# A change to a kernel

A Trainium2 kernel in raw Bass. Each change is traced through the code before it is run; then its result is given, and at the end why.

## The inputs

From the reference program:

~~~python
D_MODEL = 1024
BATCH = 1
SEQ = 2048
DEPTH = 1
DEC_BATCH = 8
DEC_SEQ = 4
PAST_LEN = 8192
PAGE_SIZE = 128
PLE_DIM = 256
EPS = 1e-6
A_HEADS = 4
A_DQK = 128
A_DV = 256
A_QK = A_HEADS * A_DQK
A_WIDTH = A_HEADS * A_DV
CONV_W = 4
CHUNK = 64
FORGET_BIAS = 3.0
B_HEADS = 8
B_KV = 2
B_HD = 128
B_WIDTH = B_HEADS * B_HD
IDX_HEADS = 8
IDX_DIM = 64
TOPK_MAX = 256
Q_BLOCK = 128
IN_SPLITS = (
    ('a_q', A_QK), ('a_k', A_QK), ('a_v', A_WIDTH), ('a_i', A_HEADS), ('a_f', A_HEADS),
    ('a_o', A_WIDTH), ('a_z', A_WIDTH),
    ('b_q', B_WIDTH), ('b_k', B_KV * B_HD), ('b_v', B_KV * B_HD), ('b_iq', IDX_HEADS * IDX_DIM),
    ('b_ik', IDX_DIM), ('b_iw', IDX_HEADS), ('b_z', B_WIDTH),
    ('g_a', D_MODEL), ('g_b', D_MODEL),
)
IN_COLS = sum(n for _, n in IN_SPLITS)
kernel_name = 'hybrid_mlstm_dsa_parallel_decode_step'
~~~

The reference program's inputs, by name, type and shape:

~~~text
x_prompt: float32 [1, 2048, 1024]
x_sample: float32 [8, 4, 1024]
cache_k: float32 [1, 640, 128, 2, 128]
cache_v: float32 [1, 640, 128, 2, 128]
cache_idx_k: float32 [1, 640, 128, 64]
page_table: int32 [8, 64]
state_C: float32 [1, 8, 4, 256, 128]
state_n: float32 [1, 8, 4, 128]
state_m: float32 [1, 8, 4]
state_conv: float32 [1, 8, 3, 1024]
p_prompt: float32 [1, 1, 2048, 256]
p_sample: float32 [1, 8, 4, 256]
w_in: float32 [1, 1024, 9296]
conv_w: float32 [1, 4, 1024]
conv_b: float32 [1, 1024]
if_bias: float32 [1, 8]
norm_a: float32 [1, 1024]
w_a_proj: float32 [1, 1024, 1024]
w_b_proj: float32 [1, 1024, 1024]
w_out: float32 [1, 1024, 1024]
norm_pre: float32 [1, 1024]
norm_post: float32 [1, 1024]
w_ple: float32 [1, 256, 1024]
w_ple_gate: float32 [1, 1024, 1024]
~~~

## The kernel

This version passes the check below. Parts that the changes do not touch are left out, as marked.

~~~python
import math
from contextlib import ExitStack
import concourse.bass as bass
from concourse import mybir
F32 = mybir.dt.float32
BF16 = mybir.dt.bfloat16
I32 = mybir.dt.int32
U32 = mybir.dt.uint32
ALU = mybir.AluOpType
ACT = mybir.ActivationFunctionType
AX_X = mybir.AxisListType.X
P = 128
D = 1024
KT = D // P
SEQ = 2048
NB = SEQ // P
DB, DT = 8, 4
SR = DB * DT
# ... lines 19 to 21 left out
GW = ROWS // G
# ... lines 23 to 25 left out
IH, ID = 8, 64
TOPK = 256
PAST = 8192
PAGE = 128
PAGES = PAST // PAGE
# ... lines 31 to 46 left out
G_AO, G_AZ, G_BZ, G_GA, G_GB, G_ALL = 0, 8, 16, 24, 32, 40
# ... lines 48 to 50 left out
def phase_semaphores(nc, ctx, phase):
    taken = []
    def free():
        nc.clear_and_free_semaphores(taken)
        nc.all_engine_barrier()
    ctx.callback(free)
    def sem(name):
        taken.append(nc.alloc_semaphore(f"{phase}_{name}"))
        return taken[-1]
    return sem
def norm_phase(nc, c, d):
    with ExitStack() as ctx:
        sb = lambda name, shape, dt=F32: ctx.enter_context(nc.sbuf_tensor(name, shape, dt))
        sem = phase_semaphores(nc, ctx, "norm")
# ... lines 65 to 159 left out
                ins = nc.tensor.transpose(cps[:, t, :], sconv[:, t * P:(t + 1) * P], c["ident"][0:24, 0:24])
# ... lines 161 to 172 left out
def transposed_projection_phase(nc, c, d):
    with ExitStack() as ctx:
        sb = lambda name, shape, dt=F32: ctx.enter_context(nc.sbuf_tensor(name, shape, dt))
        sem = phase_semaphores(nc, ctx, "transposed_projection")
# ... lines 177 to 189 left out
        pt = ctx.enter_context(nc.psum_tensor("pt", [P, 3, 512], F32))
# ... lines 191 to 194 left out
        stored = [sem(f"stored{p}") for p in range(2)]
# ... lines 196 to 200 left out
        load_scores, move_candidates, count_pages, begin_take, take, finish_take, keep, turn_rows = sample_selection(
            nc, c, d, lambda name, shape, dt=F32: sb("ss_" + name, shape, dt), sem, pt[:, 2, :])
# ... lines 203 to 296 left out
                ins = nc.tensor.transpose(pt[0:35, t // 4, (t % 4) * P:(t % 4 + 1) * P], raw35[:, t, :], c["ident"][:, :])
# ... lines 298 to 385 left out
    for pair in range(len(TURN_PAIRS)):
# ... lines 387 to 390 left out
def projection_schedule(blocks):
    index = [[("piece", t, h2, lo, width) for h2 in range(IH // 2) for lo, width in pieces((b + 1) * P, 512)]
# ... lines 393 to 410 left out
def row_projection_and_topk_phase(nc, c, d):
    with ExitStack() as ctx:
        sb = lambda name, shape, dt=F32: ctx.enter_context(nc.sbuf_tensor(name, shape, dt))
        sem = phase_semaphores(nc, ctx, "row_projection_and_topk")
        iq = [sb(f"iq{p}", [P, 4, P]) for p in range(2)]
        relu = [sb(f"relu{p}", [P, 2, 512]) for p in range(2)]
# ... lines 417 to 466 left out
        def _(sp):
# ... lines 468 to 473 left out
            for n in range(3):
                for m in range(NT):
# ... lines 476 to 481 left out
                    if n == 0:
                        for name, lo in (("k", 0), ("v", 256)):
                            dst = d[f"o_{name}_sample"].rearrange("a b t k e -> (a b t) (k e)") if m == NB else \
# ... lines 485 to 495 left out
            for pair in range(NPAIR):
                dst = d["gt"][2 * pair:2 * pair + 2, :, :].rearrange("t p s -> p t s")
# ... lines 498 to 510 left out
        def _(pe):
            piece = 0
            for kind, n, *step in schedule:
# ... lines 514 to 550 left out
                else:
                    pair, gp = divmod(n, 2)
# ... lines 553 to 561 left out
                    for k in range(4):
                        lo, hi = k, 4 + k
# ... lines 564 to 574 left out
        def _(act):
# ... lines 576 to 583 left out
            for kind, n, *step in schedule:
# ... lines 585 to 606 left out
                if kind == "row":
# ... lines 608 to 611 left out
                    dst = st_av[0:rows, slot, :] if n else st_kv[0:rows, slot, :]
# ... lines 613 to 620 left out
                else:
# ... lines 622 to 632 left out
                    dst = (o[:, 0, :], o[:, 1, :], extra[0][:, :], o[:, 2, :], o[:, 3, :], extra[1][:, :], extra[0][:, :])[m]
                    nc.scalar.copy(dst, src).then_inc(row_out, 1)
        @block.gpsimd
        def _(pool):
# ... lines 637 to 658 left out
            for kind, n, *step in schedule:
# ... lines 660 to 695 left out
                dst = sc[:, lo:lo + width]
# ... lines 697 to 746 left out
def gate_phase(nc, c, d):
    with ExitStack() as ctx:
        sb = lambda name, shape, dt=F32: ctx.enter_context(nc.sbuf_tensor(name, shape, dt))
        sem = phase_semaphores(nc, ctx, "gate")
# ... lines 751 to 761 left out
        out, loaded = sem("m_stored"), sem("loaded")
# ... lines 763 to 821 left out
                    ins = nc.tensor.transpose(pz[:, x, n, :], src[0:4, n * P:(n + 1) * P], c["ident"][0:4, 0:4])
# ... lines 823 to 826 left out
                    ins = nc.tensor.matmul(pb[:, x, h * NB:(h + 1) * NB], c["sel"][:, h, :], src[0:4, P - 1:SEQ:P],
                                           start=True, stop=True)
# ... lines 829 to 840 left out
class Steps:
    def __init__(self, sem, *names):
        self.sem, self.names, self.done = sem, list(names), 0
        assert len(set(names)) == len(names), "a step's name is used twice"
    def __getitem__(self, name):
        return self.names.index(name) + 1
    def step(self, name):
        assert self.names[self.done] == name, (self.names[self.done], name)
        self.done += 1
        return 1
# ... lines 851 to 857 left out
    step = FIRST_SAMPLE_STEP
# ... lines 859 to 904 left out
def prompt_mixing_phase(nc, c, d, first, load_first, inputs, load_inputs, load_memory):
    with ExitStack() as ctx:
        sb = lambda name, shape, dt=F32: ctx.enter_context(nc.sbuf_tensor("mix_" + name, shape, dt))
        sem = phase_semaphores(nc, ctx, "prompt_mixing")
# ... lines 909 to 915 left out
        def part(room, key, *shape):
            lo = used.get(key, 0)
# ... lines 918 to 956 left out
        turned, bank_free = sem("turned"), [sem(f"bank_free{x}") for x in range(2)]
# ... lines 958 to 987 left out
        def _(sp):
            def load_m(i):
# ... lines 990 to 993 left out
                for dst, src in ((aqk[p][:, :, :, :], d["qt"][0:8, :, rows].rearrange("(a t) p q -> p a t q", a=2)),
                                 (av[p][:, :, 0:DV], d["r"][rows, 0:D].rearrange("q (h e) -> q h e", h=AH)),
                                 (gb[p][:, :, :], d["g_scr"][0:1, :, rows].to_broadcast([P, AH, P]))):
                    sp.dma_start(dst, src).then_inc(m_loaded[p], 16)
            def load_a(i):
# ... lines 999 to 1001 left out
                for dst, src in ((bq[p][:, :, :], d["qt"][T_BQ:T_BK, :, rows].rearrange("t p q -> p t q")),
                                 (mk[p][:, 0:(i + 1) * P], d["mask"][i, :, 0:(i + 1) * P])):
                    sp.dma_start(dst, src).then_inc(a_loaded[p], 16)
# ... lines 1005 to 1026 left out
        def _(pool):
# ... lines 1028 to 1030 left out
            def mask_decay(i):
                p = i % 2
                pool.wait_ge(m_loaded[p], 48 * (i // 2 + 1))
                nc.gpsimd.tensor_tensor(gb[p][:, :, :], gb[p][:, :, :],
                                        c["future"][:, :].unsqueeze(1).to_broadcast([P, AH, P]), ALU.add).then_inc(gb_ready, 1)
            def gather(j):
# ... lines 1037 to 1041 left out
                for half in range(2):
                    pool.indirect_dma_start(out=kvg[j % KS][:, half, :], out_offset=None,
                                            in_=d[cache].rearrange("a n s k e -> (a n s) (k e)"),
                                            in_offset=bass.IndirectOffsetOnAxis(ap=c["rowid"][:, half, r:r + 1], axis=0)
# ... lines 1046 to 1079 left out
        def _(pe):
# ... lines 1081 to 1092 left out
            for e in events:
# ... lines 1094 to 1104 left out
                elif kind == "T":
                    hd = e[2]
                    pe.wait_ge(normed, BH * i + hd + 1)
                    for q in range(key_groups(i)):
# ... lines 1109 to 1111 left out
                        ins.then_inc(turned, 1)
# ... lines 1113 to 1132 left out
                elif kind == "C":
                    pe.wait_ge(s_kT, i + 1)
                    pe.wait_ge(s_window, i + 1)
                    lo = P - 4 - 4 * i
# ... lines 1137 to 1170 left out
                elif kind == "M1":
# ... lines 1172 to 1179 left out
                    ins.then_inc(turned, 1)
# ... lines 1181 to 1212 left out
            turn(pb[0:4, 0:P], cT[:, :, DV], c["ident"][:, :]).then_inc(last_t, 1)
        def copy_groups(act, i, hd):
            for q in range(key_groups(i)):
                n = bank_no[("T", i, hd, q)]
                act.wait_ge(turned, n + 1)
# ... lines 1218 to 1222 left out
        def copy_k(act, i):
            n = bank_no[("M1", i)]
            act.wait_ge(turned, n + 1)
# ... lines 1226 to 1231 left out
        def _(act):
            for e in events:
# ... lines 1234 to 1243 left out
                elif kind == "O":
# ... lines 1245 to 1249 left out
                    nc.scalar.copy(oT[n % 2][:, :, :], po[:, :].rearrange("p (g q) -> p g q", g=4)).then_inc(oT_ready, 1)
                elif kind == "K":
# ... lines 1252 to 1254 left out
                    nc.scalar.copy(skT[p], pb[:, :].rearrange("p (k s) -> p k s", k=KV)).then_inc(s_kT, 1)
# ... lines 1256 to 1260 left out
                elif kind == "V":
                    act.wait_ge(v_mm, i + 1)
                    nc.scalar.copy(soT[:, :, i], pb[:, p * BH:(p + 1) * BH]).then_inc(v_out, 1)
# ... lines 1264 to 1296 left out
            nc.scalar.copy(dmat[0:4, 0, 0:P], pb[0:4, 0:P]).then_inc(last_out, 1)
        @block.vector
        def _(dve):
# ... lines 1300 to 1315 left out
            for e in events:
                kind, i, p = e[0], e[1], e[1] % 2
                if kind == "S":
                    hd = e[2]
                    b = (BH * i + hd) % AHEAD
                    for q, (lo, width) in enumerate(pieces((i + 1) * P)):
                        s = slot_filled(dve, (*e, q))
                        if q == 0:
                            dve.wait_ge(a_loaded[p], 32 * (i // 2 + 1))
                            if BH * i + hd >= AHEAD:
                                j, hp = divmod(BH * i + hd - AHEAD, BH)
                                dve.wait_ge(turned, bank_no[("T", j, hp, key_groups(j) - 1)] + 1)
# ... lines 1328 to 1345 left out
                elif kind == "C":
                    dve.wait_ge(s_score, i + 1)
                    bank = pb[:, :].rearrange("p (k s) -> p k s", k=KV)
                    other = sx[:, :, 0:TOPK] if i else c["sbias"][:, 0:TOPK].unsqueeze(1).to_broadcast([P, KV, TOPK])
# ... lines 1350 to 1354 left out
                elif kind == "W" and i == 0:
                    dve.wait_ge(st.sem, st["new"])
                    nc.vector.tensor_tensor(sx[:, :, TOPK:TOPK + SR], pb[:, 0:KV * SR].rearrange("p (k s) -> p k s", k=KV),
                                            c["sbias"][:, TOPK:TOPK + SR].unsqueeze(1).to_broadcast([P, KV, SR]), ALU.add
# ... lines 1359 to 1361 left out
                    nc.vector.reduce_max(stat[:, 0, :], sx[:, :, :], AX_X).then_inc(sv.sem, sv.step("max"))
# ... lines 1363 to 1411 left out
                elif kind == "Y":
                    dve.wait_ge(rms_ready, i + 1)
                    link(nc.vector.reciprocal(den[:, 0, :], den[:, 1, :]))
                    link(nc.vector.tensor_tensor(den[:, 0, :], den[:, 0, :], den[:, 2, :], ALU.mult))
                    if i:
                        dve.wait_ge(ya_stored, 16 * i)
# ... lines 1418 to 1461 stand in the diff
            nc.scalar.activation(junk[:, :], x[:, :], ACT.Square, accum_out=stat[:, 0:1]).then_inc(squared, 1)
# ... lines 1463 to 1470 stand in the diff
            dve.wait_ge(rooted, 1)
            nc.vector.reciprocal(stat[:, 2:3], stat[:, 1:2]).then_inc(rstd_ready, 1)
            dve.wait_ge(rstd_ready, 1)
            nc.vector.tensor_scalar(xs[:, :], x[:, :], stat[:, 2:3], None, ALU.mult).then_inc(scaled, 1)
            dve.wait_ge(turned, 1)
# ... lines 1476 to 1484 stand in the diff
            pe.wait_ge(scaled, 1)
            for k in range(KT):
                ins = nc.tensor.transpose(px[:, k, :], xs[:, k * P:(k + 1) * P], c["ident"][0:SR, 0:SR])
            ins.then_inc(turned, 1)
            pe.wait_ge(xT_ready, 1)
            pe.wait_ge(w_loaded, 32)
            for t, cols in enumerate((P, P, P, P, ID)):
                for k in range(KT):
                    ins = nc.tensor.matmul(pq[0:cols, t, :], w[:, k, t * P:t * P + cols], xT[:, k, :],
                                           start=k == 0, stop=k == KT - 1)
            ins.then_inc(multiplied, 1)
# ... lines 1496 to 1517 stand in the diff
        score = [sb(f"score{p}", [36, SB_COLS]) for p in range(2)]
        later = sb("later", [36, DT])
        pt = ps("pt", [P, 2, 512])
        p1 = ps("p1", [P, 2, 512])
# ... lines 1522 to 1530 stand in the diff
        new_mm, new_relu, new_sum, new_out = sem("new_mm"), sem("new_relu"), sem("new_sum"), sem("new_out")
        NG = PAGE // 2 // 8
        def copy_keys(eng, copy, half, n):
            eng.wait_ge(pages_t, n + 1)
            if n >= 2:
                eng.wait_ge(heads_mm, 2 * (n - 1))
            copy(keys[n % 2][:, 4 * half:4 * half + 4, :],
# ... lines 1538 to 1566 stand in the diff
                sp.wait_ge(new_out, q + 1)
                for b in range(2):
                    row = (2 * q + b) * DT
                    for s in range(4):
                        sp.dma_start(d["ss_scr"][s, row:row + DT, :],
                                     score[q % 2][32 * b:32 * b + DT, s * SEG:(s + 1) * SEG]).then_inc(stored[q % 2], 16)
            for p in range(2):
# ... lines 1574 to 1601 stand in the diff
                    n = 2 * q + b
                    if n:
                        pe.wait_ge(new_relu, n)
                    nc.tensor.matmul(pn[0:32, 0:DT], iqd[0:64, n, 0, :, :].rearrange("p h t -> p (h t)"),
                                     ik[:, n * DT:(n + 1) * DT], start=True, stop=True).then_inc(new_mm, 1)
# ... lines 1607 to 1613 stand in the diff
                        if n:
                            pe.wait_ge(keys_out[half], n)
                        for k in range(4):
                            kp = 8 * g + 4 * half + k
                            ins = nc.tensor.transpose(pt[:, half, k * P:(k + 1) * P], pages[q % 2][:, kp * P:(kp + 1) * P],
                                                      c["ident"][:, :])
                    ins.then_inc(pages_t, 1)
                def total(g):
# ... lines 1622 to 1631 stand in the diff
                    for e in range(2):
                        pe.wait_ge(keys_out[e], n + 1)
                    for b in range(2):
                        if n:
                            pe.wait_ge(relu_ready[b], n)
                        nc.tensor.matmul(p1[0:64, b, :], iqd[:, 2 * q + b, :, :, :].rearrange("p e h t -> p (e h t)"),
                                         keys[n % 2][:, :, 64 * b:64 * b + 64], start=True, stop=True).then_inc(heads_mm, 1)
                    if g + 1 < NG:
                        turn(g + 1)
# ... lines 1641 to 1647 stand in the diff
                    if q >= 2:
                        act.wait_ge(new_sum, q - 1)
                    nc.scalar.activation(rnew[q % 2][64 * b:64 * b + 32, :], pn[0:32, 0:DT], ACT.Relu,
                                         scale=float(ID) ** -0.5).then_inc(new_relu, 1)
                copy_keys(act, nc.scalar.copy, 0, NG * q)
                for g in range(NG):
# ... lines 1654 to 1660 stand in the diff
                        copy_keys(act, nc.scalar.copy, 0, n + 1)
# ... lines 1662 to 1686 stand in the diff
                    dve.wait_ge(stored[q % 2], 16 * 8 * (q // 2))
                nc.vector.tensor_tensor(score[q % 2][:, PAST:SB_COLS], pn2[0:36, 0:DT], later[:, :], ALU.add).then_inc(new_out, 1)
                copy_keys(dve, nc.vector.tensor_copy, 1, NG * q)
                for g in range(NG):
# ... lines 1691 to 1697 stand in the diff
                        copy_keys(dve, nc.vector.tensor_copy, 1, n + 1)
                    copy_scores(dve, nc.vector.tensor_copy, 1, n)
ONE = 32
def sample_selection(nc, c, d, sb, sem, bank):
    score = sb("score", [P, SEG])
    val = sb("val", [P, TOPK])
    idx = sb("idx", [P, TOPK], U32)
# ... lines 1705 to 1710 left out
    pint = sb("pint", [SR, 2, TOPK], I32)
    pfl = sb("pfl", [SR, 2, TOPK])
    ptab = sb("ptab", [SR, PAGES], I32)
# ... lines 1714 to 1722 left out
    loaded, moved, chain = sem("loaded"), sem("moved"), sem("chain")
    merged_ready, turned, copied, iota_ready, select_done = sem("merged_ready"), sem("turned"), sem("copied"), sem("iota_ready"), sem("select_done")
# ... lines 1725 to 1729 left out
    def load(sp):
        sp.dma_start(score[:, :], d["ss_scr"].rearrange("s r k -> (s r) k")).then_inc(loaded, 16)
        for b in range(DB):
            sp.dma_start(ptab[DT * b:DT * b + DT, :], d["page_table"][b:b + 1, :].to_broadcast([DT, PAGES])).then_inc(loaded, 16)
# ... lines 1734 to 1740 left out
    def begin(dve):
        for s in range(4):
            nc.vector.memset(segb[32 * s:32 * s + 32, :], float(s * SEG + 1))
        dve.wait_ge(iota_ready, 1)
        link(nc.vector.tensor_copy(iota[:, :], pint[:, 0, 0:PAGES]))
        dve.wait_ge(loaded, 16 * (1 + DB))
        link(nc.vector.tensor_copy(ptf[:, :], ptab[:, :]))
# ... lines 1748 to 1788 left out
        nc.vector.tensor_copy(expand[:, :, :], c["ident"][0:SR, 0:SR].unsqueeze(2).to_broadcast([SR, SR, 4])
                              ).then_inc(select_done, 1)
    def keep(dve):
        dve.wait_ge(turned, 2)
        nc.vector.tensor_copy(c["rowid"][:, :, :], bank[:, 0:2 * SR].rearrange("p (a r) -> p a r", a=2)).then_inc(copied, 1)
        nc.vector.tensor_copy(c["sbias"][:, :], bank[:, 2 * SR:3 * SR + TOPK]).then_inc(copied, 1)
    def turn(pe):
        pe.wait_ge(select_done, 1)
        for a in range(2):
            ins = nc.tensor.transpose(bank[:, a * SR:(a + 1) * SR], phys[:, a * P:(a + 1) * P], c["ident"][0:SR, 0:SR])
        ins.then_inc(turned, 1)
        nc.tensor.matmul(bank[:, 2 * SR:3 * SR + TOPK], expand[:, :, :].rearrange("p r g -> p (r g)"), bias[:, :],
                         start=True, stop=True).then_inc(turned, 1)
    return load, move, count, begin, take, finish, keep, turn
MEMORY_INPUTS = 16 * (4 + 2 * DB)
def sample_memory_inputs(nc, c, d, ctx):
    sb = lambda name, shape, dt=F32: ctx.enter_context(nc.sbuf_tensor("sm_" + name, shape, dt))
    sem = phase_semaphores(nc, ctx, "sample_memory_inputs")
    C = sb("C", [P, DB, AH, 2, P])
# ... lines 1808 to 1813 left out
    loaded, c_loaded = sem("loaded"), sem("c_loaded")
    def load(sp):
        sp.dma_start(qk[:, :, :, :], d["qt"][0:8, :, SEQ:ROWS].rearrange("(a t) p s -> p a t s", a=2)).then_inc(loaded, 16)
        sp.dma_start(vr[:, :, :].rearrange("p h e -> p (h e)"), d["r"][SEQ:ROWS, 0:D]).then_inc(loaded, 16)
        sp.dma_start(m0[:, :], d["state_m"][0].rearrange("b h -> h b")).then_inc(loaded, 16)
        sp.dma_start(n8[:, :, :].rearrange("p h e -> p (h e)"), d["state_n"][0].rearrange("b h e -> b (h e)")).then_inc(loaded, 16)
        for b in range(DB):
            rows = slice(DT * b, DT * b + DT)
            sp.dma_start(m0r[rows, :], d["state_m"][0, b:b + 1, :].to_broadcast([DT, AH])).then_inc(loaded, 16)
            sp.dma_start(nr[rows, :, :].rearrange("p h e -> p (h e)"),
                         d["state_n"][0, b:b + 1].rearrange("b h e -> b (h e)").to_broadcast([DT, AH * P])).then_inc(loaded, 16)
# ... lines 1825 to 1828 left out
def sample_memory_phase(nc, c, d, inputs):
    with ExitStack() as ctx:
        sb = lambda name, shape, dt=F32: ctx.enter_context(nc.sbuf_tensor("sm_" + name, shape, dt))
        sem = phase_semaphores(nc, ctx, "sample_memory")
# ... lines 1833 to 1861 left out
        C, qk, vr, m0, m0r, nr, n8, loaded, c_loaded = inputs
        stored = sem("stored")
        g = Steps(sem("pool_steps"), "qz0", "fut0", "fut1", "fut2", "ones")
        v = Steps(sem("vector_steps"), "last", "bm", "m", "b", "g", "row", "gl", "wi0", "em0", "ws0", "wpr0",
                  "wpx", "wpb", "kwz", "qz", "sd", "qn", "qnr", "hh", "den0", "den1", "den2", "den3", "den4", "rden",
                  "decay", "n0", "n1", "rms", "rr", "ya")
        a = Steps(sem("scalar_steps"), "wi", "em", "ws", "wpr", "dm", "kw", "q", "inter", "sq", "rt")
        t = Steps(sem("tensor_steps"), "rows", "last", "dm", "kq", "wpb", "intra", "inter", "n8")
# ... lines 1870 to 1873 left out
        def _(sp):
            sp.wait_ge(v.sem, v["b"])
            sp.dma_start(d["o_m_sample"][0].rearrange("b h -> h b"), mt[:, DT - 1:SR:DT]).then_inc(stored, 16)
            sp.wait_ge(v.sem, v["n1"])
            sp.dma_start(d["o_n_sample"][0].rearrange("b h e -> b (h e)"), n8[:, :, :].rearrange("p h e -> p (h e)")).then_inc(stored, 16)
            sp.wait_ge(v.sem, v["ya"])
            sp.dma_start(d["y"][SEQ:ROWS, 0:D], ya[:, :, :].rearrange("p h e -> p (h e)")).then_inc(stored, 16)
            for hh in range(AH):
                sp.wait_ge(upd_done, 4 * (hh + 1))
                for x in range(2):
                    sp.dma_start(d["o_C_sample"][0, :, hh, x * P:(x + 1) * P, :].rearrange("b p e -> p b e"), C[:, :, hh, x, :]
                                 ).then_inc(stored, 16)
            sp.wait_ge(stored, 16 * (3 + 2 * AH))
# ... lines 1887 to 1898 left out
        def _(dve):
            def step(ins, name):
                ins.then_inc(v.sem, v.step(name))
                dve.wait_ge(v.sem, v[name])
            nc.vector.memset(one4[:, :], 1.0)
            id32 = c["ident"][0:SR, 0:SR].rearrange("p (b t) -> p b t", t=DT)
            step(nc.vector.tensor_copy(last[:, :, :], id32[:, :, DT - 1:DT].to_broadcast([SR, DB, DT])), "last")
            step(nc.vector.reduce_sum(bm[:, :], id32, AX_X), "bm")
            dve.wait_ge(loaded, MEMORY_INPUTS)
# ... lines 1908 to 1977 left out
        def _(act):
            def step(ins, name):
                ins.then_inc(a.sem, a.step(name))
# ... lines 1981 to 1993 left out
            for n in range(AH * DB):
# ... lines 1995 to 1997 left out
                nc.scalar.copy(cT[n % 2][:, :, :], pc[n % 2][:, 0:2 * P].rearrange("p (x e) -> p x e", x=2)).then_inc(c_out, 1)
# ... lines 1999 to 2014 left out
                ins = nc.tensor.transpose(pa[0:SR, 4 * x:4 * x + 4], src[:, :], c["ident"][0:4, 0:4])
# ... lines 2016 to 2023 left out
                nc.tensor.matmul(o, c["sel"][:, hh, 0:SR], gt[:, :], start=True, stop=False)
                nc.tensor.matmul(o, c["ident"][0:SR, 0:SR], fut[:, :, :].rearrange("p b t -> p (b t)"), start=False, stop=True)
# ... lines 2026 to 2031 left out
                    ins = nc.tensor.transpose(pn[0:SR, x, hh * P:(hh + 1) * P], qk[:, 1 - x, hh, :], c["ident"][:, :])
# ... lines 2033 to 2047 left out
                    ins = nc.tensor.transpose(pc[n % 2][:, x * P:(x + 1) * P], C[:, n % DB, n // DB, x, :], c["ident"][:, :])
# ... lines 2049 to 2069 left out
def first_weights(nc, c, d, ctx):
    sem = phase_semaphores(nc, ctx, "first_weights")
# ... lines 2072 to 2081 left out
def turn_piece(t):
    g, i = divmod(t, PIECES)
    lo = g * GW + i * P
# ... lines 2085 to 2099 left out
def output_phase(nc, c, d, first):
    with ExitStack() as ctx:
        sb = lambda name, shape, dt=F32: ctx.enter_context(nc.sbuf_tensor("out_" + name, shape, dt))
        sem = phase_semaphores(nc, ctx, "output")
        w1, na, wa_loaded = first
        w2 = sb("w2", [P, KT, D])
# ... lines 2106 to 2134 left out
        turned, yT_ready, prod_mm, evac, gate_step, added = (
            sem(n) for n in ("turned", "yT_ready", "prod_mm", "evac", "gate_step", "added"))
# ... lines 2137 to 2145 left out
        def _(sp):
            def load_piece(t):
                _, lo, w, _ = turn_piece(t)
                s = t % 2
                if t >= 2:
                    sp.wait_ge(turned, t - 1)
                sp.dma_start(yin[s][0:w, :], d["y"][lo:lo + w, :]).then_inc(y_loaded[s], 16)
# ... lines 2153 to 2162 left out
            def load_zb(g, half):
                if g or half:
                    sp.wait_ge(yb_ready, 2 * g + half)
                lo = G_BZ + KT // 2 * half
# ... lines 2167 to 2182 left out
            sp.dma_start(w2[:, :, :], d["w_b_proj"].rearrange("a (k p) n -> (a p) k n", p=P)).then_inc(wb_loaded, 16)
# ... lines 2184 to 2194 left out
            sp.dma_start(npost[:, :], d["norm_post"][0:1, :].to_broadcast([P, D])).then_inc(npost_loaded, 16)
# ... lines 2196 to 2199 left out
            sp.dma_start(w2[:, :, :], d["w_ple_gate"].rearrange("a (k p) n -> (a p) k n", p=P)).then_inc(wg_loaded, 16)
# ... lines 2201 to 2206 left out
        def _(pool):
            for kind, e, *_ in events:
# ... lines 2209 to 2216 left out
                elif kind == "unit":
                    q, m = divmod(e, KT)
                    g, branch = divmod(q, 2)
                    if branch:
                        dst = mT[:, m, g * GW:(g + 1) * GW]
                        pool.wait_ge(evac, e + 1)
                        nc.gpsimd.tensor_tensor(dst, dst, part[m % 2][:, :], ALU.add).then_inc(added, 1)
            for n in range(NT):
                pool.wait_ge(y_ready, n + 1)
                dst = d["y_sample"].rearrange("b t c -> (b t) c") if n == NB else \
                    d["y_prompt"].rearrange("a (n q) c -> (a n) q c", q=P)[n]
                pool.dma_start(dst, x[n % 3][0:tile_rows(n), :]).then_inc(x_stored[n % 3], 16)
        @block.tensor
        def _(pe):
            for kind, e, *_ in events:
                if kind == "turn":
# ... lines 2233 to 2239 left out
                    ins.then_inc(turned, 1)
# ... lines 2241 to 2275 left out
            for n in range(NT):
# ... lines 2277 to 2302 left out
                product(U[3], lambda k: xT[:, k, 0:rows], w2, rows).then_inc(gate_mm, 1)
# ... lines 2304 to 2307 left out
        def _(act):
# ... lines 2309 to 2364 left out
            for n in range(NT):
# ... lines 2366 to 2374 left out
                dst, src = turned_half(0, rows)
                nc.scalar.copy(dst, src).then_inc(xT_a, 1)
# ... lines 2377 to 2384 left out
        def _(dve):
            for kind, e, *half in events:
                if kind == "turn":
                    g, _, w, off = turn_piece(e)
                    dve.wait_ge(turned, e + 1)
# ... lines 2390 to 2406 left out
                else:
# ... lines 2408 to 2414 left out
                    dst = part[m % 2][:, :] if branch else mT[:, m, g * GW:(g + 1) * GW]
                    nc.vector.tensor_tensor(dst, U[e % 4 // 2][:, e % 2, 0:GW], gm[e % 4][:, :], ALU.mult).then_inc(evac, 1)
# ... lines 2417 to 2431 left out
            for n in range(NT):
# ... lines 2433 to 2436 left out
                dst, src = turned_half(1, rows)
                nc.vector.tensor_copy(dst, src).then_inc(xT_v, 1)
# ... lines 2439 to 2445 left out
                nc.vector.tensor_tensor(x[n % 3][0:rows, :], x[n % 3][0:rows, :], sg2[0:rows, :], ALU.add).then_inc(y_ready, 1)
def allocate(nc, d):
    t = lambda name, shape, dt=F32: nc.dram_tensor(name, shape, dt, kind="Internal").ap()
    d["qt"] = t("qt_scr", (T_ALL, P, ROWS))
    d["r"] = t("r_scr", (ROWS, RCOLS))
    d["gt"] = t("gt_scr", (G_ALL, P, ROWS))
    d["y"] = t("y_scr", (ROWS, D))
# ... lines 2453 to 2463 stand in the diff
    with ExitStack() as top:
        top.enter_context(nc.allow_non_contiguous_dma(reason="a few small vectors are loaded by column"))
        c = {}
        def sb(name, shape, dt=F32):
            c[name] = top.enter_context(nc.sbuf_tensor(name, shape, dt))
        sb("ident", [P, P])
# ... lines 2470 to 2477 stand in the diff
            sbp("ikT", [P, ROWS])
            sbp("sm", [P, NT, 72])
            sbp("xnT", [P, KT, ROWS])
            with ExitStack() as turned:
                c["us"] = turned.enter_context(nc.sbuf_tensor("us", [P, KT, DB, 7], F32))
                norm_phase(nc, c, d)
                transposed_projection_phase(nc, c, d)
            row_projection_and_topk_phase(nc, c, d)
        def sbt(name, shape, dt=F32, ctx=top):
            c[name] = ctx.enter_context(nc.sbuf_tensor(name, shape, dt))
        sbt("sel", [4, 4, P])
# ... lines 2489 to 2491 left out
        with ExitStack() as ahead:
            inputs, load_inputs, load_memory = sample_memory_inputs(nc, c, d, ahead)
            with ExitStack() as mixing:
# ... lines 2495 to 2497 left out
                with ExitStack() as gates:
# ... lines 2499 to 2503 left out
INS = ["x_prompt", "x_sample", "cache_k", "cache_v", "cache_idx_k", "page_table", "state_C", "state_n", "state_m",
       "state_conv", "p_prompt", "p_sample", "w_in", "conv_w", "conv_b", "if_bias", "norm_a", "w_a_proj",
       "w_b_proj", "w_out", "norm_pre", "norm_post", "w_ple", "w_ple_gate"]
OUTS = [("y_prompt", (1, SEQ, D)), ("y_sample", (DB, DT, D)),
        ("o_k_prompt", (1, 1, SEQ, KV, HD)), ("o_v_prompt", (1, 1, SEQ, KV, HD)), ("o_ik_prompt", (1, 1, SEQ, ID)),
        ("o_C_prompt", (1, 1, AH, DV, DQK)), ("o_n_prompt", (1, 1, AH, DQK)), ("o_m_prompt", (1, 1, AH)),
        ("o_conv_prompt", (1, 1, 3, D)),
        ("o_k_sample", (1, DB, DT, KV, HD)), ("o_v_sample", (1, DB, DT, KV, HD)), ("o_ik_sample", (1, DB, DT, ID)),
        ("o_C_sample", (1, DB, AH, DV, DQK)), ("o_n_sample", (1, DB, AH, DQK)), ("o_m_sample", (1, DB, AH)),
        ("o_conv_sample", (1, DB, 3, D))]
def kernel(**inputs):
# ... lines 2515 to 2520 left out
    for name in INS:
        a = _np.ascontiguousarray(inputs[name])
        arrays[f"in_{name}"] = a
        d[name] = nc.dram_tensor(f"in_{name}", a.shape, _mybir.dt.from_np(a.dtype), kind="ExternalInput").ap()
    for name, shape in OUTS:
        d[name] = nc.dram_tensor(f"out_{name}", shape, F32, kind="ExternalOutput").ap()
# ... lines 2527 to 2529 left out
~~~

## The check

Each version is built for the chip and then run in the instruction-level simulator with its race detector on. The run must end, and the outputs must be finite and agree with the reference within bounds. A version can fail by a data race, a semaphore race, a deadlock, NaN or inf, wrong values, a read of memory that it has not written, or a refusal by the build. The simulator fills memory that was never written with NaN and refuses most reads of bytes that still belong to an earlier tile.

## Change 1, to the kernel above

~~~diff
--- before.py
+++ after.py
@@ -1418,44 +1418,70 @@
                     for hh in range(AH):
                         nc.vector.tensor_scalar(ya[:, hh, :], h[:, hh, 0:DV], den[:, 0, hh:hh + 1], None, ALU.mult
                                                 ).then_inc(ya_ready, 1)
-def sample_index_projection_phase(nc, c, d):
+GATHERS = DB // 2
+SB_COLS = PAST + DT
+SEG = SB_COLS // 4
+def sample_index_operands(nc, ctx):
+    o = {}
+    for name, shape, dt in (("pages0", [P, PAGE * ID], F32), ("pages1", [P, PAGE * ID], F32), ("ptab", [P, GATHERS], I32),
+                            ("iqd", [P, DB, 2, IH, DT], F32), ("w2", [P, GATHERS, 2, 64], F32), ("ik", [ID, SR], F32)):
+        o[name] = ctx.enter_context(nc.sbuf_tensor("si_" + name, shape, dt))
+    sem = phase_semaphores(nc, ctx, "sample_index_operands")
+    o["paged"] = [sem(f"paged{p}") for p in range(2)]
+    return o
+def gather_pages(pool, d, o, q):
+    return pool.indirect_dma_start(out=o[f"pages{q % 2}"][:, :], out_offset=None,
+                                   in_=d["cache_idx_k"].rearrange("a n s e -> (a n) (s e)"),
+                                   in_offset=bass.IndirectOffsetOnAxis(ap=o["ptab"][:, q:q + 1].bitcast(U32), axis=0)
+                                   ).then_inc(o["paged"][q % 2], 16)
+def sample_index_projection_phase(nc, c, d, o):
     with ExitStack() as ctx:
         sb = lambda name, shape, dt=F32: ctx.enter_context(nc.sbuf_tensor("sp_" + name, shape, dt))
         sem = phase_semaphores(nc, ctx, "sample_index_projection")
         NC = C_IK + 72 - C_IQ
+        iqd, w2, ik = o["iqd"], o["w2"], o["ik"]
+        msel = sb("msel", [P, 2, 64])
+        iwc = sb("iwc", [P, GATHERS])
+        member = sb("member", [SR, 2 * DT])
+        pair = sb("pair", [SR, GATHERS])
+        iwx = sb("iwx", [SR, 2, 2, IH, DT])
         x, xs, junk = (sb(n, [SR, D]) for n in ("x", "xs", "junk"))
         stat = sb("stat", [SR, 3])
         gcol = sb("gcol", [P, KT])
         xT = sb("xT", [P, KT, SR])
         w = sb("w", [P, KT, NC])
-        out = sb("out", [P, 5, SR])
-        iw = sb("iw", [SR, IH])
         px = ctx.enter_context(nc.psum_tensor("sp_px", [P, KT, SR], F32))
         pq = ctx.enter_context(nc.psum_tensor("sp_pq", [P, 5, SR], F32))
         pw = ctx.enter_context(nc.psum_tensor("sp_pw", [SR, IH], F32))
+        pwc = ctx.enter_context(nc.psum_tensor("sp_pwc", [P, GATHERS], F32))
         loaded, w_loaded, ident_step, eps_set = sem("loaded"), sem("w_loaded"), sem("ident_step"), sem("eps_set")
         squared, rooted, rstd_ready, scaled = sem("squared"), sem("rooted"), sem("rstd_ready"), sem("scaled")
-        turned, xT_ready, multiplied, out_ready, stored = sem("turned"), sem("xT_ready"), sem("multiplied"), sem("out_ready"), sem("stored")
+        turned, xT_ready, multiplied = sem("turned"), sem("xT_ready"), sem("multiplied")
+        ptab_loaded, zeroed, chosen, spread, spread_mm, operands = (
+            sem(n) for n in ("ptab_loaded", "zeroed", "chosen", "spread", "spread_mm", "operands"))
         block = ctx.enter_context(nc.Block())
         @block.sync
         def _(sp):
             sp.dma_start(x[:, :], d["x_sample"].rearrange("b t c -> (b t) c")).then_inc(loaded, 16)
+            for q in range(GATHERS):
+                sp.dma_start(o["ptab"][:, q:q + 1], d["page_table"][2 * q:2 * q + 2, :].rearrange("b (p a) -> (b p) a", a=1)
+                             ).then_inc(ptab_loaded, 16)
             sp.dma_start(gcol[:, :], d["norm_pre"].rearrange("a (t p) -> (a p) t", p=P)).then_inc(loaded, 16)
             w_in = d["w_in"].rearrange("a (k p) n -> (a p) k n", p=P)
             for half in range(2):
                 ks = slice(half * KT // 2, (half + 1) * KT // 2)
                 sp.dma_start(w[:, ks, :], w_in[:, ks, C_IQ:C_IQ + NC]).then_inc(w_loaded, 16)
-            sp.wait_ge(out_ready, 3)
-            sp.dma_start(d["iq_scr"].rearrange("t p s -> p t s"), out[:, 0:4, :]).then_inc(stored, 16)
-            sp.dma_start(d["ik_scr"], out[0:ID, 4, :]).then_inc(stored, 16)
-            sp.dma_start(d["iw_scr"], iw[:, :]).then_inc(stored, 16)
-            sp.wait_ge(stored, 48)
         @block.gpsimd
         def _(pool):
             nc.gpsimd.memset(c["ident"][:, :], 0.0).then_inc(ident_step, 1)
             pool.wait_ge(ident_step, 1)
             nc.gpsimd.affine_select(out=c["ident"][:, :], in_=c["ident"][:, :], compare_op=ALU.not_equal,
                                     fill=1.0, base=0, pattern=[[-1, P]], channel_multiplier=1).then_inc(ident_step, 1)
+            nc.gpsimd.memset(msel[:, :, :], 0.0).then_inc(zeroed, 1)
+            pool.wait_ge(ptab_loaded, 16 * GATHERS)
+            for q in range(2):
+                gather_pages(pool, d, o, q)
+            nc.gpsimd.memset(iqd[:, :, :, :, :], 0.0).then_inc(zeroed, 1)
         @block.scalar
         def _(act):
             act.wait_ge(loaded, 32)
@@ -1463,8 +1489,11 @@
             act.wait_ge(squared, 1)
             act.wait_ge(eps_set, 1)
             nc.scalar.activation(stat[:, 1:2], stat[:, 0:1], ACT.Sqrt, scale=1.0 / D, bias=c["eps"][0:SR, 0:1]).then_inc(rooted, 1)
-            act.wait_ge(multiplied, 2)
-            nc.scalar.copy(iw[:, :], pw[:, :]).then_inc(out_ready, 1)
+            act.wait_ge(multiplied, 1)
+            act.wait_ge(zeroed, 2)
+            for e in range(2):
+                nc.scalar.copy(iqd[64:128, :, 1, e:IH:2, :].rearrange("p b h t -> p h b t"),
+                               pq[64 * e:64 * e + 64, 0:4, :].rearrange("p h (b t) -> p h b t", t=DT)).then_inc(operands, 1)
         @block.vector
         def _(dve):
             nc.vector.memset(c["eps"][:, :], EPS).then_inc(eps_set, 1)
@@ -1476,9 +1505,35 @@
             dve.wait_ge(loaded, 32)
             nc.vector.tensor_tensor(xT[:, :, :], px[:, :, :], gcol[:, :].unsqueeze(2).to_broadcast([P, KT, SR]), ALU.mult
                                     ).then_inc(xT_ready, 1)
+            id32 = c["ident"][0:SR, 0:SR].rearrange("p (q m) -> p q m", q=GATHERS)
+            dve.wait_ge(ident_step, 2)
+            dve.wait_ge(zeroed, 1)
+            nc.vector.reduce_sum(member[:, :], id32.rearrange("p q m -> p m q"), AX_X).then_inc(chosen, 1)
+            nc.vector.reduce_sum(pair[:, :], id32, AX_X).then_inc(chosen, 1)
+            for b in range(2):
+                for e in range(2):
+                    lo = 64 * b + 32 * e
+                    nc.vector.reduce_sum(msel[lo:lo + 32, e, 32 * b:32 * b + DT],
+                                         c["ident"][lo:lo + 32, lo:lo + 32].rearrange("p (h t) -> p t h", t=DT),
+                                         AX_X).then_inc(chosen, 1)
             dve.wait_ge(multiplied, 1)
-            nc.vector.tensor_copy(out[:, 0:4, :], pq[:, 0:4, :]).then_inc(out_ready, 1)
-            nc.vector.tensor_copy(out[0:ID, 4, :], pq[0:ID, 4, :]).then_inc(out_ready, 1)
+            dve.wait_ge(zeroed, 2)
+            for e in range(2):
+                nc.vector.tensor_copy(iqd[0:64, :, 0, e:IH:2, :].rearrange("p b h t -> p h b t"),
+                                      pq[64 * e:64 * e + 64, 0:4, :].rearrange("p h (b t) -> p h b t", t=DT)).then_inc(operands, 1)
+            nc.vector.tensor_copy(ik[:, :], pq[0:ID, 4, :]).then_inc(operands, 1)
+            dve.wait_ge(multiplied, 2)
+            dve.wait_ge(chosen, 6)
+            for b in range(2):
+                nc.vector.tensor_tensor(iwx[:, b, :, :, :], pw[:, :].unsqueeze(1).unsqueeze(3).to_broadcast([SR, 2, IH, DT]),
+                                        member[:, DT * b:DT * b + DT].unsqueeze(1).unsqueeze(2).to_broadcast([SR, 2, IH, DT]),
+                                        ALU.mult).then_inc(spread, 1)
+            dve.wait_ge(spread_mm, 1)
+            nc.vector.tensor_copy(iwc[:, :], pwc[:, :]).then_inc(spread, 1)
+            dve.wait_ge(spread, 3)
+            for q in range(GATHERS):
+                nc.vector.tensor_scalar(w2[:, q, :, :], msel[:, :, :], iwc[:, q:q + 1], float(IH) ** -0.5,
+                                        ALU.mult, ALU.mult).then_inc(operands, 1)
         @block.tensor
         def _(pe):
             pe.wait_ge(ident_step, 2)
@@ -1496,22 +1551,16 @@
             for k in range(KT):
                 ins = nc.tensor.matmul(pw[:, :], xT[:, k, :], w[:, k, NC - IH:NC], start=k == 0, stop=k == KT - 1)
             ins.then_inc(multiplied, 1)
-GATHERS = DB // 2
-SB_COLS = PAST + DT
-SEG = SB_COLS // 4
-def sample_index_phase(nc, c, d):
+            pe.wait_ge(spread, 2)
+            nc.tensor.matmul(pwc[:, :], iwx[:, :, :, :, :].rearrange("p b e h t -> p (b e h t)"), pair[:, :],
+                             start=True, stop=True).then_inc(spread_mm, 1)
+def sample_index_phase(nc, c, d, o):
     with ExitStack() as ctx:
         sb = lambda name, shape, dt=F32: ctx.enter_context(nc.sbuf_tensor("si_" + name, shape, dt))
         sem = phase_semaphores(nc, ctx, "sample_index")
         ps = lambda name, shape: ctx.enter_context(nc.psum_tensor("si_" + name, shape, F32))
-        pages = [sb(f"pages{p}", [P, PAGE * ID]) for p in range(2)]
-        ptab = sb("ptab", [P, GATHERS], I32)
-        iq = sb("iq", [P, IH, SR])
-        iqd = sb("iqd", [P, DB, 2, IH, DT])
-        iwc = sb("iwc", [P, GATHERS])
-        msel = sb("msel", [P, 2, 36])
-        w2 = sb("w2", [P, GATHERS, 2, 36])
-        ik = sb("ik", [ID, SR])
+        pages, paged = [o["pages0"], o["pages1"]], o["paged"]
+        iqd, w2, ik = o["iqd"], o["w2"], o["ik"]
         keys = [sb(f"keys{p}", [P, 8, P]) for p in range(2)]
         relu = [sb(f"relu{p}", [P, 512]) for p in range(2)]
         rnew = [sb(f"rnew{p}", [P, DT]) for p in range(2)]
@@ -1522,9 +1571,7 @@
         p2 = ps("p2", [P, 2, 512])
         pn = ps("pn", [P, 512])
         pn2 = ps("pn2", [P, 512])
-        loaded, paged, stored = sem("loaded"), [sem(f"paged{p}") for p in range(2)], [sem(f"score_stored{p}") for p in range(2)]
-        setup = Steps(sem("setup"), "msel0", "sel0", "sel1", "sel2", "sel3", "iqd0", "iqd1", "w2")
-        iwr, zeroed = sem("iw_reordered"), sem("zeroed")
+        stored, zeroed = [sem(f"score_stored{p}") for p in range(2)], sem("zeroed")
         pages_t, keys_out = sem("pages_t"), [sem("keys_out_scalar"), sem("keys_out_vector")]
         heads_mm, relu_ready = sem("heads_mm"), [sem("relu_ready_scalar"), sem("relu_ready_vector")]
         sum_mm, score_out = sem("sum_mm"), [sem("score_out_even"), sem("score_out_odd")]
@@ -1538,29 +1585,14 @@
                  pt[:, half, :].rearrange("p (k s) -> p k s", k=4)).then_inc(keys_out[half], 1)
         def copy_scores(eng, copy, e, n):
             q, g = n // NG, n % NG
-            eng.wait_ge(sum_mm, 2 * n + 1 + e)
+            eng.wait_ge(sum_mm, n + 1)
             if g == 0 and q >= 2:
                 eng.wait_ge(stored[q % 2], 16 * 8 * (q // 2))
             dst = score[q % 2][:, 0:PAST].rearrange("r (p k) -> r k p", k=PAGE)[:, 16 * g + e:16 * g + 16:2, :]
-            copy(dst, p2[0:36, e, :].rearrange("r (k p) -> r k p", k=8)).then_inc(score_out[e], 1)
+            copy(dst, p2[64 * e:64 * e + 36, n % 2, :].rearrange("r (k p) -> r k p", k=8)).then_inc(score_out[e], 1)
         block = ctx.enter_context(nc.Block())
         @block.sync
         def _(sp):
-            for q in range(GATHERS):
-                sp.dma_start(ptab[:, q:q + 1], d["page_table"][2 * q:2 * q + 2, :].rearrange("b (p a) -> (b p) a", a=1)
-                             ).then_inc(loaded, 16)
-            qsrc = d["iq_scr"].rearrange("t (e d) s -> d (t e) s", e=2)
-            for e in range(2):
-                sp.dma_start(iq[64 * e:64 * e + 64, :, :], qsrc).then_inc(loaded, 16)
-            sp.dma_start(ik[:, :], d["ik_scr"]).then_inc(loaded, 16)
-            for b in range(2):
-                for h in range(IH):
-                    sp.dma_start(d["iwc_scr"][b, h], d["iw_scr"].rearrange("(q b t) h -> b h t q", b=2, t=DT)[b, h]).then_inc(iwr, 16)
-            sp.wait_ge(iwr, 16 * 2 * IH)
-            for b in range(2):
-                for e in range(2):
-                    sp.dma_start(iwc[64 * b + 32 * e:64 * b + 32 * e + 32, :],
-                                 d["iwc_scr"][b].rearrange("h t q -> (h t) q")).then_inc(loaded, 16)
             for q in range(GATHERS):
                 for e in range(2):
                     sp.wait_ge(score_out[e], NG * (q + 1))
@@ -1574,28 +1606,19 @@
                 sp.wait_ge(stored[p], 16 * 8 * GATHERS // 2)
         @block.gpsimd
         def _(pool):
-            nc.gpsimd.memset(iqd[:, :, :, :, :], 0.0).then_inc(zeroed, 1)
-            nc.gpsimd.memset(msel[:, :, :], 0.0).then_inc(zeroed, 1)
             for p in range(2):
                 nc.gpsimd.memset(rnew[p][:, :], 0.0).then_inc(zeroed, 1)
             nc.gpsimd.memset(later[:, :], 0.0).then_inc(zeroed, 1)
-            pool.wait_ge(zeroed, 5)
+            pool.wait_ge(zeroed, 3)
             for b in range(2):
                 nc.gpsimd.affine_select(out=later[32 * b:32 * b + DT, :], in_=later[32 * b:32 * b + DT, :],
                                         compare_op=ALU.is_ge, fill=HIDDEN, base=0, pattern=[[-1, DT]],
                                         channel_multiplier=1).then_inc(zeroed, 1)
-            pool.wait_ge(zeroed, 7)
-            pool.wait_ge(loaded, 16 * (GATHERS + 7))
-            for q in range(GATHERS):
-                if q >= 2:
-                    pool.wait_ge(pages_t, NG * (q - 1))
-                pool.indirect_dma_start(out=pages[q % 2][:, :], out_offset=None,
-                                        in_=d["cache_idx_k"].rearrange("a n s e -> (a n) (s e)"),
-                                        in_offset=bass.IndirectOffsetOnAxis(ap=ptab[:, q:q + 1].bitcast(U32), axis=0)
-                                        ).then_inc(paged[q % 2], 16)
+            for q in range(2, GATHERS):
+                pool.wait_ge(pages_t, NG * (q - 1))
+                gather_pages(pool, d, o, q)
         @block.tensor
         def _(pe):
-            pe.wait_ge(setup.sem, setup["w2"])
             for q in range(GATHERS):
                 pe.wait_ge(paged[q % 2], 16 * (q // 2 + 1))
                 for b in range(2):
@@ -1607,7 +1630,7 @@
                 pe.wait_ge(new_relu, 2 * q + 2)
                 if q:
                     pe.wait_ge(new_out, q)
-                nc.tensor.matmul(pn2[0:36, 0:DT], w2[:, q, 0, :], rnew[q % 2][:, :], start=True, stop=True).then_inc(new_sum, 1)
+                nc.tensor.matmul(pn2[0:36, 0:DT], w2[:, q, 0, 0:36], rnew[q % 2][:, :], start=True, stop=True).then_inc(new_sum, 1)
                 def turn(g):
                     n = NG * q + g
                     for half in range(2):
@@ -1622,10 +1645,11 @@
                     n = NG * q + g
                     for e in range(2):
                         pe.wait_ge(relu_ready[e], n + 1)
-                    for e in range(2):
-                        if n:
-                            pe.wait_ge(score_out[e], n)
-                        nc.tensor.matmul(p2[0:36, e, :], w2[:, q, e, :], relu[n % 2][:, :], start=True, stop=True).then_inc(sum_mm, 1)
+                    if n >= 2:
+                        for e in range(2):
+                            pe.wait_ge(score_out[e], n - 1)
+                    nc.tensor.matmul(p2[:, n % 2, :], w2[:, q, :, :].rearrange("p e m -> p (e m)"), relu[n % 2][:, :],
+                                     start=True, stop=True).then_inc(sum_mm, 1)
                 turn(0)
                 for g in range(NG):
                     n = NG * q + g
@@ -1641,7 +1665,7 @@
                     total(g)
         @block.scalar
         def _(act):
-            act.wait_ge(zeroed, 7)
+            act.wait_ge(zeroed, 5)
             for q in range(GATHERS):
                 for b in range(2):
                     act.wait_ge(new_mm, 2 * q + b + 1)
@@ -1654,7 +1678,7 @@
                     n = NG * q + g
                     act.wait_ge(heads_mm, 2 * n + 1)
                     if n >= 2:
-                        act.wait_ge(sum_mm, 2 * (n - 1))
+                        act.wait_ge(sum_mm, n - 1)
                     nc.scalar.activation(relu[n % 2][0:64, :], p1[0:64, 0, :], ACT.Relu, scale=float(ID) ** -0.5
                                          ).then_inc(relu_ready[0], 1)
                     if g + 1 < NG:
@@ -1662,25 +1686,7 @@
                     copy_scores(act, nc.scalar.copy, 0, n)
         @block.vector
         def _(dve):
-            dve.wait_ge(zeroed, 7)
-            dve.wait_ge(loaded, 16 * (GATHERS + 7))
-            nc.vector.tensor_copy(msel[0:1, 0, 0:1], msel[0:1, 0, 0:1]).then_inc(setup.sem, setup.step("msel0"))
-            dve.wait_ge(setup.sem, setup["msel0"])
-            for b in range(2):
-                for e in range(2):
-                    lo = 64 * b + 32 * e
-                    nc.vector.reduce_sum(msel[lo:lo + 32, e, 32 * b:32 * b + DT],
-                                         c["ident"][lo:lo + 32, lo:lo + 32].rearrange("p (h t) -> p t h", t=DT),
-                                         AX_X).then_inc(setup.sem, setup.step(f"sel{2 * b + e}"))
-            for e in range(2):
-                nc.vector.tensor_copy(iqd[64 * e:64 * e + 64, :, e, :, :],
-                                      iq[64 * e:64 * e + 64, :, :].rearrange("p h (b t) -> p b h t", t=DT)
-                                      ).then_inc(setup.sem, setup.step(f"iqd{e}"))
-            dve.wait_ge(setup.sem, setup["sel3"])
-            for q in range(GATHERS):
-                ins = nc.vector.tensor_scalar(w2[:, q, :, :], msel[:, :, :], iwc[:, q:q + 1], float(IH) ** -0.5,
-                                              ALU.mult, ALU.mult)
-            ins.then_inc(setup.sem, setup.step("w2"))
+            dve.wait_ge(zeroed, 5)
             for q in range(GATHERS):
                 dve.wait_ge(new_sum, q + 1)
                 if q >= 2:
@@ -1691,7 +1697,7 @@
                     n = NG * q + g
                     dve.wait_ge(heads_mm, 2 * n + 2)
                     if n >= 2:
-                        dve.wait_ge(sum_mm, 2 * (n - 1))
+                        dve.wait_ge(sum_mm, n - 1)
                     nc.vector.tensor_scalar(relu[n % 2][64:128, :], p1[0:64, 1, :], float(ID) ** -0.5, 0.0,
                                             ALU.mult, ALU.max).then_inc(relu_ready[1], 1)
                     if g + 1 < NG:
@@ -2453,11 +2459,7 @@
     d["ybt"] = t("ybt_scr", (BH, P, ROWS))
     d["gates"] = t("gates_scr", (8, ROWS))
     d["mask"] = t("mask_scr", (NB, P, SEQ), BF16)
-    d["iq_scr"] = t("iq_scr", (4, P, SR))
-    d["ik_scr"] = t("ik_scr", (ID, SR))
-    d["iwc_scr"] = t("iwc_scr", (2, IH, DT, GATHERS))
     d["ss_scr"] = t("ss_scr", (4, SR, SEG))
-    d["iw_scr"] = t("iw_scr", (SR, IH))
     d["g_scr"] = t("g_scr", (1, AH, SEQ))
 def program(nc, d):
     allocate(nc, d)
@@ -2470,8 +2472,10 @@
         sb("eps", [P, 1])
         sb("rowid", [P, 2, SR], U32)
         sb("sbias", [P, TOPK + SR])
-        sample_index_projection_phase(nc, c, d)
-        sample_index_phase(nc, c, d)
+        with ExitStack() as index:
+            operands = sample_index_operands(nc, index)
+            sample_index_projection_phase(nc, c, d, operands)
+            sample_index_phase(nc, c, d, operands)
         with ExitStack() as proj:
             def sbp(name, shape, dt=F32):
                 c[name] = proj.enter_context(nc.sbuf_tensor(name, shape, dt))
~~~

### Trace

1. The diff, hunk by hunk.
 - `sample_index_operands` allocates si_pages0/1, si_ptab, si_iqd, si_w2, si_ik and two `paged` semaphores; `gather_pages` wraps the page gather.
 - The projection phase gains msel, iwc, member, pair, iwx, PSUM `sp_pwc`, and semaphores ptab_loaded, zeroed, chosen, spread, spread_mm, operands. It loses out, iw, three stores, out_ready and stored.
 - Pool clears msel and iqd and issues gathers 0 and 1. Scalar and Vector build iqd from `pq`. Vector builds w2, with a new matmul into pwc.
 - The index phase loses its loads and setup. Its per-e matmuls into `p2[0:36, e, :]` become one 128-row matmul into `p2[:, n % 2, :]`. sum_mm counts drop to one per n, and zeroed waits drop from 7 to 5.
 - Four DRAM scratch tensors go, and `program` wraps both phases in `index`.

2. Lifetime. The operands are taken before either phase and released after both, so the phase-local tensors lie above them. The `si_` SBUF names left in the index phase (keys, relu, rnew, score, later) do not repeat the operand names. Largest items in the projection phase: pages 2 x 32768 B, w 8 x 584 x 4 = 18688 B, three [32,1024] tensors 12288 B, iqd 2048 B, w2 2048 B. The sum is far under 208 KiB.

3. Page table and early gathers. Four column loads bring ptab_loaded to 64, and Pool waits `16 * GATHERS` = 64 before both gathers. They write pages0 and pages1 and increment paged[0] and paged[1]. Could the phase-end clear hit an increment in flight? `paged` sits in a different `taken` list, freed only at the end of `index`. Tensor waits paged[0] at 16 then 32, and paged[1] likewise, before that. In the index phase q = 2 waits pages_t >= 8: all eight transposes groups of q = 0 are done, so pages0 is free. For q = 3 the wait is 16. Closed.

4. zeroed in projection. The msel clear gives 1 and the iqd clear gives 2. Vector's `zeroed >= 1` guards msel. Could the iqd clear meet it first? Both are compute instructions on Pool's FIFO queue, and each of the eight cores takes its share in order, while completion needs all cores. The iqd clear therefore cannot complete before msel's. Both writers of iqd wait for 2.

5. iqd contents. The removed path put head 2t+e, dimension d, at partition 64*half+d. The new Vector copies read `pq[64e:64e+64, 0:4]` into `iqd[0:64, :, 0, e:IH:2, :]`: source t goes to head e+2t. Scalar does the same into `iqd[64:128, :, 1, ...]`. Both APs are [64, 4, 8, 4] with three free dims; out steps are 8, 64, 1. The starts 0 and 64 with 64 partitions stay inside the array. All other elements keep the cleared zero. The values match.

6. Do Scalar and Vector collide on pq? Both wait `multiplied >= 1` and `zeroed >= 2`, and both begin with `pq[0:64]`. These are two unordered reads of one bank and the same quadrants. The Trainium skill's PSUM page states that even read against read there raises PSUM_COLLISION on silicon. Neither instruction writes pq, so there is no data hazard and the bytes do not depend on order. A simulator race detector looking for conflicting data accesses has none here; one modelling read-read bank conflicts would report it. This stays a residual risk rather than closing fully. The iqd writes are on disjoint partitions.

7. Selectors. s = 8q + 4b + t. `id32` is [32, 4, 8]; summing over q gives member[s, m] = 1 where s % 8 = m, and summing over m gives pair[s, q] = 1 where s // 8 = q. Four msel sums follow, so chosen reaches 1 + 1 + 4 = 6, equal to `wait_ge(chosen, 6)`. The msel blocks start at partitions 0, 32, 64, 96 and columns 32b..32b+3, all inside 64. `ident_step >= 2` precedes them.

8. Weights. iwx[s, b, e, h, t] = pw[s, h] * member[s, 4b+t]. The broadcasts are [32,1,8,1] and [32,1,1,4] to [32,2,8,4]; one input is in PSUM and one in SBUF, which is legal. Vector waits multiplied 2 for pw. The matmul has lhsT [32, 2*2*8*4 = 128] and rhs [32, 4], out [128, 4]. Row 64b+32e+4h+t, column q, is iw[8q+4b+t, h], exactly what the DRAM reorder gave. Tensor waits spread 2, after Vector waited chosen 6, so pair is ordered too. spread_mm then guards the pwc copy, spread becomes 3, and `wait_ge(spread, 3)` guards the iwc reads. msel was covered by chosen 6. w2 gets all 128 columns for each q.

9. Bank of pwc. Could its `start=True` damage a live group? The pq and pw groups have already ended (multiplied 2 precedes spread), and clearing bits leaves data. Sharing a bank with pq would also put a Tensor write beside Scalar's pq reads, but the before version already wrote pw on Tensor while Vector read pq after multiplied 1. That overlap would have been just as exposed, so a shared, checked bank does not fit the kernel that passed.

10. Hand-over to the index phase. Nobody waits `operands` (2 + 3 + 4 = 9 increments). The readers of iqd, w2 and ik are in the next Block, and `free` clears after the Block closes, then runs `all_engine_barrier`. The increments come from Scalar and Vector compute instructions, not from unfinished DMAs. What Block does on exit is not printed; the clear in front of the barrier rests on it.

11. Merged matmul. `w2[:, q].rearrange("p e m -> p (e m)")` is [128, 128], the moving operand 512 wide, and the output one bank. Row 64e + 32b + t sums relu partitions 64b+32e+4h+t over h, the old slice e. `copy_scores` reads `p2[64e:64e+36, n % 2]`: start 64 with 36 partitions, rows all written. The Scalar copy touches quadrants 0-1 and the Vector copy quadrants 2-3 of the bank. The PSUM page calls different quadrants of one bank clean.

12. Counts in the loop. n = 0, 1: no score_out wait, since banks 0 and 1 are fresh. n = 2: score_out[e] >= 1 on both, so copies of n = 0 are done before bank 0 is rewritten. n = 17: >= 16, copies through n = 15. Last, n = 31: >= 30, copies through n = 29. sum_mm: copies wait n + 1; relu slot reuse waits n - 1, so matmul n - 2 is done. At n = 31 that is 30, which 31 earlier matmuls can meet. The sync side still waits score_out 8, 16, 24, 32. No cycle: matmul n needs the copies of n - 2 and the relus of n, which follow the copies of n - 1, and none of these waits for a `sum_mm` count beyond that of matmul n - 1.

13. Index zeroed. Two rnew clears plus later make 3, waited before the two selects, giving 5. Scalar and Vector wait 5. Tensor reads rnew only after new_relu, which Scalar issues past that wait. `w2[:, q, 0, 0:36]` keeps 36 rows for pn2.

14. Weighing. Values, counts and lifetimes agree. The riskiest new access is the w2/iwc chain with the early gather; `dve.wait_ge(spread, 3)` and the `paged` waits close them. What remains is the unordered pair of reads of pq, a hazard on silicon with no writer. The forecast is a pass, with a bank conflict as the main alternative.

Verdict before the run: it passes the check (chance of passing: 82 in 100).

### Result

The version failed with a data race.

~~~text
PsumBankConflict: PSUM bank conflict (core 0): DVE READ(sp_pq) and the earlier Activation READ(sp_pq) both use PSUM bank 1, partitions 0-31, and nothing orders them: the earlier instruction is Activation instruction #3 and engine DVE is only synchronized with Activation instructions through #2.
Prior Instruction I-85 : ACT TensorCopy wait:S[sample_index_projection_zeroed]>=2 out=[dt.float32@si_iqd_set+32800:[[512, 64], [8, 4], [64, 8], [1, 4]]] in=[dt.float32@sp_pq_set:[[160, 64], [1, 128]]]  update:S[sample_index_projection_operands]++1
Current Instruction I-107 : DVE TensorCopy wait:S[sample_index_projection_zeroed]>=2 out=[dt.float32@si_iqd_set:[[512, 64], [8, 4], [64, 8], [1, 4]]] in=[dt.float32@sp_pq_set:[[160, 64], [1, 128]]]  update:S[sample_index_projection_operands]++1
~~~

## Trying a fix

Step 6 found this fault: I-85 (Activation) and I-107 (DVE) are those e = 0 reads, in bank 1. The `ik` copy also reads `pq[0:64]`. Scalar must follow all three Vector reads; `operands` at 3 supplies that, since Scalar's own increments come after the wait.

~~~diff
--- before.py
+++ after.py
@@ -1492,4 +1492,5 @@
             act.wait_ge(multiplied, 1)
             act.wait_ge(zeroed, 2)
+            act.wait_ge(operands, 3)
             for e in range(2):
                 nc.scalar.copy(iqd[64:128, :, 1, e:IH:2, :].rearrange("p b h t -> p h b t"),
~~~

Vector's two iqd copies and its ik copy raise `operands` to 3 before Scalar touches `pq`, so no read pair stays unordered. Vector's four w2 increments come later on the same engine, after the three counted, so the wait has no semaphore race. Vector waits for nothing that Scalar does after this point, so no cycle arises. No memory is added. A fault in the index phase that this stop hid is the main risk. Chance of passing: 86 in 100.

The patched version passed the check.

The run confirms that the order closes the reported pair and that the check finds no second fault behind it; the patched version was not run on a chip. The patch cures the fault and keeps the change, giving up the overlap of Scalar's iqd copies with Vector's three `pq` reads. "Scalar must follow" is too strong: Vector following Scalar would also order them. The waits on `multiplied` and `zeroed` in front are now implied by it.

## Why change 1 failed

The rule that decides the case is in the PSUM page of the Trainium skill: two engines on one bank and one 32-partition quadrant must be kept apart in time, reads against reads included. On a chip, overlapping reads bring an error status and mostly wrong data for the colliding readers. Before the change, `pq` had one reader, Vector, while Scalar copied `pw`, so these lines needed no wait between the two engines.

The trace in hindsight. Step 6 quoted the skill's rule that reads collide too, and then left open whether the checker reports them: "one modelling read-read bank conflicts would report it". The forecast of a pass took the other branch, with nothing on the page to support it. Its claim that there is no data hazard and that "the bytes do not depend on order" is false on a chip, where colliding reads return wrong data. The check's wording lists a data race and does not mention bank conflicts, but no wait on the page orders Scalar against Vector here, and the skill's rule makes such a pair a fault. That was reason enough to forecast a failure. Step 14 repeated the error by weighing a certain missing order as a leftover risk.

Step 9 is loose too: the earlier pass is evidence that `pw` does not share a bank with `pq`, because the removed `out` copies waited only for `multiplied` 1, but it says nothing about the bank of the new `pwc`. No printed wait orders the matmul into `pwc` against Scalar's reads of `pq`, so that pair is safe only if the two tensors lie in different banks.

To carry over. When a change gives a second engine an access to a PSUM bank, look for waits, direct or through other engines, that order the two engines in each 32-partition quadrant that both touch, whichever tensor or columns they access and even if neither writes.
